# A change to a kernel

A Trainium2 kernel in raw Bass. Each change is traced through the code before it is run; then its result is given, and at the end why.

## The inputs

From the reference program:

~~~python
D_MODEL = 1024
BATCH = 1
SEQ = 1024
DEPTH = 1
MEM_LEN = 256
CONV_CH = D_MODEL // 4
CONV_K = 3
DIFF_HEADS = 4
DIFF_QK_DIM = D_MODEL // 16
DIFF_V_DIM = 2 * DIFF_QK_DIM
MEM_HEADS = 4
MEM_HEAD_DIM = D_MODEL // 16
DIFF_QK_TOTAL = DIFF_HEADS * 2 * DIFF_QK_DIM
DIFF_V_TOTAL = DIFF_HEADS * DIFF_V_DIM
MEM_TOTAL = MEM_HEADS * MEM_HEAD_DIM
IN_WIDTH = 3 * CONV_CH + 2 * DIFF_QK_TOTAL + DIFF_V_TOTAL + MEM_TOTAL
MIX_WIDTH = CONV_CH + DIFF_V_TOTAL + MEM_TOTAL
IN_SPLITS = (CONV_CH, 2 * CONV_CH, 3 * CONV_CH,
             3 * CONV_CH + DIFF_QK_TOTAL,
             3 * CONV_CH + 2 * DIFF_QK_TOTAL,
             3 * CONV_CH + 2 * DIFF_QK_TOTAL + DIFF_V_TOTAL)
N_BUCKETS = 32
MAX_DISTANCE = 128
Q_BLOCK = 128
N_EXPERTS = 32
TOP_K = 4
D_EXPERT = D_MODEL
SWIGLU_ALPHA = 1.702
SWIGLU_LIMIT = 7.0
EXPERT_BLOCK = 128
EPS = 1e-5
NEG = -1e30
kernel_name = "hymba_conv_diffattn_mem_moe_block"
_drawn_inputs = setup_inputs
def setup_inputs(seed: int = 0) -> dict:
    key = jax.random.key(seed)
    ks = jax.random.split(key, 20)
    f32 = jnp.float32
    L, D = DEPTH, D_MODEL
    nrm = lambda k, shape, s: jax.random.normal(k, shape, f32) * s
    gain = lambda k, shape: 1.0 + 0.01 * jax.random.normal(k, shape, f32)
    return {
        "x": jax.random.normal(ks[0], (BATCH, SEQ, D), f32),
        "mem": jax.random.normal(ks[1], (BATCH, MEM_LEN, D), f32),
        "rel_bias": nrm(ks[2], (N_BUCKETS, DIFF_HEADS), 0.5),
        "attn_norm_g": gain(ks[3], (L, D)),
        "w_mix_in": nrm(ks[4], (L, D, IN_WIDTH), D ** -0.5),
        "conv_w": nrm(ks[5], (L, CONV_K, CONV_CH), CONV_K ** -0.5),
        "lambda_qk": nrm(ks[6], (L, 4, DIFF_QK_DIM), 0.1),
        "diff_subln_g": gain(ks[7], (L, DIFF_V_DIM)),
        "mem_norm_g": gain(ks[8], (L, D)),
        "w_mem_kv": nrm(ks[9], (L, D, 2 * MEM_TOTAL), D ** -0.5),
        "w_mix_out": nrm(ks[10], (L, MIX_WIDTH, D), MIX_WIDTH ** -0.5),
        "ffn_norm_g": gain(ks[11], (L, D)),
        "router_w": nrm(ks[12], (L, D, N_EXPERTS), D ** -0.5),
        "router_b": nrm(ks[13], (L, N_EXPERTS), 0.01),
        "w_gate_up": nrm(ks[14], (L, N_EXPERTS, D, 2 * D_EXPERT), D ** -0.5),
        "b_gate_up": nrm(ks[15], (L, N_EXPERTS, 2 * D_EXPERT), 0.01),
        "w_down": nrm(ks[16], (L, N_EXPERTS, D_EXPERT, D), D_EXPERT ** -0.5),
        "b_down": nrm(ks[17], (L, N_EXPERTS, D), 0.01),
        "final_norm_g": gain(ks[18], (D,)),
    }
def setup_inputs(seed=0):
    import zlib
    import numpy as np
    out = dict(_drawn_inputs(seed))
    spreads = {}
    factors = {'diff_subln_g': 19.639,
     'mem_norm_g': 23.475,
     'b_gate_up': 34.859,
     'b_down': 118.953,
     'final_norm_g': 193.134,
     'ffn_norm_g': 5.739,
     'router_b': 19.197}
    for name, (base, spread) in spreads.items():
        noise = np.random.default_rng([zlib.crc32(name.encode()), seed]).standard_normal(out[name].shape)
        drawn = base * np.exp(spread * noise) if base else spread * noise
        out[name] = __import__('jax').numpy.asarray(drawn.astype(out[name].dtype))
    for name, factor in factors.items():
        out[name] = (out[name] * factor).astype(out[name].dtype)
    return out
~~~

## The kernel

This version passes the check below. Parts that the changes do not touch are left out, as marked.

~~~python
import math
from contextlib import ExitStack
import numpy as np
import concourse.bass as bass
from concourse import mybir
f32 = mybir.dt.float32
bf16 = mybir.dt.bfloat16
i32 = mybir.dt.int32
u32 = mybir.dt.uint32
ALU = mybir.AluOpType
ACT = mybir.ActivationFunctionType
AX = mybir.AxisListType
P = 128
D = 1024
S = 1024
KD = D // P
NT = S // P
HALF = 512
MEM = 256
HEADS = 4
QK = 64
VD = 128
UW = 256
EXPERTS = 32
TOPK = 4
BUCKETS = 32
MAX_DISTANCE = 128
EPS = 1e-5
NEG = -1e30
LAM_INIT = 0.8 - 0.6 * math.exp(-0.3 * 0)
ALPHA = 1.702
LIMIT = 7.0
SCALE = QK ** -0.5
SLOTS = 12
PHASE1_SLOTS = 4
GU_UNITS = 8
DOWN_UNITS = 4
CAP = 384
BLOCKS = CAP // P
MAX_ITEMS = EXPERTS + S * TOPK // CAP
ENTRIES = MAX_ITEMS + 2
SIZES = [64, 96, 128, 160, 192, 224, 256, 320, 384]
LIST = EXPERTS * S
LIST_PAD = P
ROWS = S + P
LINE = S + P
def distance_one_hot():
    n = np.arange(S - 1, -1, -1, dtype=np.int32)
    exact = BUCKETS // 2
    nf = np.maximum(n, 1).astype(np.float32)
    large = exact + (np.log(nf / np.float32(exact)) / np.float32(math.log(MAX_DISTANCE / exact))
                     * np.float32(BUCKETS - exact)).astype(np.int32)
    bucket = np.where(n < exact, n, np.minimum(large, BUCKETS - 1))
    return (np.arange(BUCKETS)[:, None] == bucket[None, :]).astype(np.float32)
def hymba_kernel(nc, a, out):
    ctx = ExitStack()
    with ctx:
        def sb(name, shape, dt=f32):
            return ctx.enter_context(nc.sbuf_tensor(name, shape, dt))
        def sem(name):
            return ctx.enter_context(nc.semaphore(name))
        line_d = nc.dram_tensor("bias_line", (HEADS, LINE), f32, kind="Internal").ap()
        h_d = nc.dram_tensor("normed_rows", (ROWS, D), f32, kind="Internal").ap()
        acc_d = nc.dram_tensor("residual_rows", (ROWS, D), f32, kind="Internal").ap()
        list_d = nc.dram_tensor("expert_lists", (LIST + LIST_PAD, 2), f32, kind="Internal").ap()
# ... lines 66 to 68 left out
        r_bias = sb("region_bias", [P, 4096])
        r_mem = sb("region_mem", [P, 3072])
        work = sb("work", [P, 6144])
        def slot(s):
            return ring[:, s, :].rearrange("p (k c) -> p k c", k=KD)
# ... lines 74 to 86 left out
        wk = work[:, :].rearrange("p (s n) -> p s n", n=1024)
        xg = r_v[:, 0:BLOCKS * D].rearrange("p (b n) -> p b n", b=BLOCKS)
        xT = r_bias[:, 0:KD * CAP].rearrange("p (k t) -> p k t", k=KD)
        actT = r_mem[:, 0:KD * CAP].rearrange("p (k t) -> p k t", k=KD)
        flat_mix = mixT[:, :, :].rearrange("p k t -> p (k t)")
        yT = flat_mix[:, 0:KD * CAP].rearrange("p (k t) -> p k t", k=KD)
        y_rows = flat_mix[:, KD * CAP:KD * CAP + BLOCKS * D].rearrange("p (b n) -> p b n", b=BLOCKS)
# ... lines 94 to 96 left out
        ident = sb("ident", [P, P])
        tri = sb("tri", [P, P], bf16)
        ones_b = sb("ones_b", [P, P], bf16)
        vecs = sb("vecs", [30, P])
        vecT = sb("vecT", [P, 30])
        attn_g, mem_g, ffn_g = (vecT[:, 8 * n:8 * n + 8] for n in range(3))
        taps = vecT[:, 24:30]
# ... lines 104 to 137 left out
        e_rstd = sb("e_rstd", [P, NT])
        h2T = wk[:, 5, :].rearrange("p (k t) -> p k t", k=KD)
# ... lines 140 to 163 left out
        table = sb("table", [4, 64], i32)
        idx_next = sb("idx_next", [P, BLOCKS, 2])
        idx_now = sb("idx_now", [P, BLOCKS, 2])
        idx_last = sb("idx_last", [P, BLOCKS, 2])
        nothing = sb("nothing", [1, 2 * BLOCKS, 16])
        ps = ctx.enter_context(nc.psum_tensor("ps", [P, 8, 512], f32))
        names = (
# ... lines 171 to 178 left out
            "units_used", "gate_ready", "gate_read", "sig_ready", "up_ready", "up_read", "act_ready",
            "down_ready", "yT_act", "yT_dve", "xT_ps", "xT_act", "xT_dve", "idx_in", "idx_moved", "bias_now",
# ... lines 181 to 184 left out
        s_gather = [sem(f"gathered{b}") for b in range(BLOCKS)]
        s_scatter = [sem(f"scattered{b}") for b in range(BLOCKS)]
        s_yps = [sem(f"y_ps{b}") for b in range(BLOCKS)]
        s_yact = [sem(f"y_act{b}") for b in range(BLOCKS)]
        s_ydve = [sem(f"y_dve{b}") for b in range(BLOCKS)]
        s_final = [sem(f"final_in{n}") for n in range(4)]
# ... lines 191 to 233 left out
        def group_source(g):
            bank = ps[:, g % 8, :]
            kind = groups[g][1]
            if kind in ("v", "km", "vm"):
                return bank.rearrange("p (a n) -> p a n", a=2)
            return {"line": bank[0:HEADS, :], "bdn": bank[:, 0:256]}.get(kind, bank)
        NG = len(groups)
        first_of = {kind: min(g for g in range(NG) if groups[g][1] == kind) for kind in ("line", "bgu", "rev")}
        conv_ready = max(g for g in range(NG) if groups[g][0] in (0, 1, 2))
        block = ctx.enter_context(nc.Block())
        @block.sync
        def _(sp):
            x_v = a["x"][0]
            mem_v = a["mem"][0]
            def load_x(t):
                if t >= 4:
                    sp.wait_ge(s["x_turned"], t - 3)
                src = x_v[P * t:P * t + P, :] if t < NT else mem_v[P * (t - NT):P * (t - NT) + P, :]
                sp.dma_start(wk[:, t % 4, :], src).then_inc(s_x[t % 4], 16)
            def load_unit(n):
                if n >= PHASE1_SLOTS:
                    last = max(g for g in range(NG) if groups[g][0] == n - PHASE1_SLOTS)
                    sp.wait_ge(s["proj_done"], last + 1)
                sp.dma_start(slot(n % PHASE1_SLOTS), units[n]).then_inc(s_w[n % PHASE1_SLOTS], 16)
            sp.dma_start(wk[:, 0, :], x_v[0:P, :]).then_inc(s_x[0], 16)
            for n, name in enumerate(("attn_norm_g", "mem_norm_g", "ffn_norm_g")):
                sp.dma_start(vecs[8 * n:8 * n + 8, :], a[name][0].rearrange("(k p) -> k p", p=P)).then_inc(s["vecs_in"], 16)
            sp.dma_start(vecs[24:30, :], a["conv_w"][0].rearrange("t (c p) -> (t c) p", p=P)).then_inc(s["vecs_in"], 16)
            for t in range(1, 4):
# ... lines 263 to 292 left out
            for i in range(NT + 1):
# ... lines 294 to 307 left out
            def unit_source(e, u):
                if u < GU_UNITS:
                    col = D * (u % 2) + UW * (u // 2)
                    w = w_gu
                else:
                    col = UW * (u - GU_UNITS)
                    w = w_dn
                return w[:, bass.ds(e, 1), :, col:col + UW].rearrange("p e k n -> p (e k) n")
# ... lines 316 to 320 left out
            with sp.Fori(0, MAX_ITEMS) as k:
                here = sp.value_load(table[2:3, bass.ds(k + 2, 1)], min_val=0, max_val=CAP + 1)
                with sp.If(here > 0):
                    e = sp.value_load(table[0:1, bass.ds(k + 2, 1)], min_val=0, max_val=EXPERTS - 1)
                    for u in range(SLOTS):
                        sp.wait_ge(s["units_used"], k * SLOTS + (u + 1))
                        sp.dma_start(slot(u), unit_source(e, u)).then_inc(s_w[u], 16)
            for b in range(BLOCKS):
                sp.wait_ge(s_scatter[b], 16 * (MAX_ITEMS + 2))
            for t in range(NT):
                if t >= 4:
# ... lines 332 to 344 left out
        def _(pool):
# ... lines 346 to 388 left out
            def load_list(entry):
                first = pool.value_load(table[1:2, entry], min_val=0, max_val=LIST + LIST_PAD - CAP)
                pool.dma_start(idx_next[:, :, :], list_d[bass.ds(first, CAP), :].rearrange("(b p) two -> p b two", p=P))\
                    .then_inc(s["idx_in"], 16)
            def gather(entry):
                size = pool.value_load(table[2:3, entry], min_val=0, max_val=CAP + 1)
                for b in range(BLOCKS):
                    with pool.If(size > P * b + 1):
                        pool.indirect_dma_start(
                            xg[:, b, :], None, h_d[:, :],
                            bass.IndirectOffsetOnAxis(ap=idx_next.bitcast(i32)[:, b, 0:1], axis=0)).then_inc(s_gather[b], 16)
                    with pool.Else():
                        pool.dma_start(nothing[0:1, 2 * b, :], ident[0:1, 0:16]).then_inc(s_gather[b], 16)
# ... lines 402 to 406 left out
            pool.tensor_copy(idx_now[:, :, :], idx_next[:, :, :]).then_inc(s["idx_moved"], 1)
            with pool.Fori(0, MAX_ITEMS + 1) as it:
                size_now = pool.value_load(table[2:3, bass.ds(it + 1, 1)], min_val=0, max_val=CAP + 1)
                size_last = pool.value_load(table[2:3, bass.ds(it, 1)], min_val=0, max_val=CAP + 1)
                with pool.If(size_now > 0):
                    for b in range(BLOCKS):
                        pool.wait_ge(s_gather[b], it * 16 + 16)
                    pool.wait_ge(s["idx_moved"], it + 1)
                    load_list(bass.ds(it + 2, 1))
                    pool.wait_ge(s["xT_ps"], it * KD + KD)
                    pool.wait_ge(s["idx_in"], it * 16 + 32)
                    gather(bass.ds(it + 2, 1))
                for b in range(BLOCKS):
# ... lines 420 to 441 left out
                    pool.tensor_copy(idx_now[:, :, :], idx_next[:, :, :]).then_inc(s["idx_moved"], 1)
        @block.tensor
        def _(pe):
            def mm(o, l, r, first, last):
                return pe.matmul(o, l, r, start=first, stop=last)
            pe.wait_ge(s["ident_made"], 1)
            pe.wait_ge(s["vecs_in"], 64)
            pe.transpose(ps[:, 0, 0:30], vecs[:, :], ident[0:30, 0:30]).then_inc(s["vecT_ps"], 1)
            for t in range(10):
                pe.wait_ge(s["x_normed"], t + 1)
                if t == 0:
                    pe.wait_ge(s["vecT_made"], 1)
                if t in (4, 8):
                    pe.wait_ge(s["h_act"], t)
# ... lines 456 to 534 left out
            NU = NT * HEADS
# ... lines 536 to 619 left out
            pe.wait_ge(s["tab_f"], 1)
            pe.transpose(ps[0:4, 5, 0:64], table_f[:, :], ident[0:64, 0:64]).then_inc(s["tab_ps"], 1)
            pe.wait_ge(s["tab_made"], 1)
            def turn_rows(done):
                for b in range(BLOCKS):
                    pe.wait_ge(s_gather[b], done * 16 + 16)
                for k in range(KD):
                    if k >= 2:
                        pe.wait_ge(s["xT_act"] if k % 2 == 0 else s["xT_dve"], done * 4 + k // 2)
                    for b in range(BLOCKS):
                        last = pe.transpose(ps[:, 6 + k % 2, P * b:P * b + P], xg[:, b, P * k:P * k + P], ident[:, :])
                    last.then_inc(s["xT_ps"], 1)
            def up_products(it, n):
                pe.wait_ge(s["xT_act"], it * 4 + 4)
                pe.wait_ge(s["xT_dve"], it * 4 + 4)
                for j in range(KD):
                    for bank, side, read, ready in ((j % 2, 0, "gate_read", "gate_ready"), (2 + j % 2, 1, "up_read", "up_ready")):
                        u = 2 * (j // 2) + side
                        if j % 2 == 0:
                            pe.wait_ge(s_w[u], it * 16 + (80 if u < PHASE1_SLOTS else 16))
                        pe.wait_ge(s[read], it * 8 + 1 + max(j - 1, 0))
                        for k in range(KD):
                            last = mm(ps[:, bank, 0:n], slot(u)[:, k, P * (j % 2):P * (j % 2) + P], xT[:, k, 0:n], k == 0, k == KD - 1)
                        last.then_inc(s[ready], 1)
                    if j % 2:
                        pe.wait_ge(s["up_ready"], it * 8 + (j + 1))
                        pe.sem_inc(s["units_used"], 2)
            def down_products(it, n):
                pe.wait_ge(s["act_ready"], it * 8 + 9)
                for m in range(KD):
                    u = GU_UNITS + m // 2
                    if m % 2 == 0:
                        pe.wait_ge(s_w[u], it * 16 + 16)
                    pe.wait_ge(s["yT_act"] if m % 2 == 0 else s["yT_dve"], it * 4 + 1 + m // 2)
                    for k in range(KD):
                        last = mm(ps[:, 4 + m % 2, 0:n], slot(u)[:, k, P * (m % 2):P * (m % 2) + P], actT[:, k, 0:n], k == 0, k == KD - 1)
                    last.then_inc(s["down_ready"], 1)
                    if m % 2:
                        pe.wait_ge(s["down_ready"], it * 8 + (m + 1))
                        pe.sem_inc(s["units_used"], 1)
            turn_rows(0)
            with pe.Fori(0, MAX_ITEMS + 1) as it:
                size_last = pe.value_load(table[2:3, bass.ds(it, 1)], min_val=0, max_val=CAP + 1)
                kind_now = pe.value_load(table[3:4, bass.ds(it + 1, 1)], min_val=0, max_val=len(SIZES))
                for c, n in enumerate(SIZES):
                    with pe.If(kind_now == c + 1):
                        up_products(it, n)
                for b in range(BLOCKS):
                    with pe.If(size_last > P * b + 1):
                        pe.wait_ge(s["yT_act"], it * 4 + 1)
                        pe.wait_ge(s["yT_dve"], it * 4 + 1)
                        for half in range(2):
                            if b == 0:
                                pe.wait_ge(s["xT_act"] if half == 0 else s["xT_dve"], it * 4 + 4)
                            else:
                                pe.wait_ge(s_yact[b - 1] if half == 0 else s_ydve[b - 1], it + 1)
                            for m in range(4):
                                last = pe.transpose(ps[:, 6 + half, P * m:P * m + P], yT[:, 4 * half + m, P * b:P * b + P], ident[:, :])
                            last.then_inc(s_yps[b], 1)
                    with pe.Else():
                        pe.drain().then_inc(s_yps[b], 2)
                with pe.If(kind_now > 0):
                    for b in range(BLOCKS):
                        pe.wait_ge(s_yact[b], it + 1)
                        pe.wait_ge(s_ydve[b], it + 1)
                    turn_rows(it + 1)
                for c, n in enumerate(SIZES):
                    with pe.If(kind_now == c + 1):
                        down_products(it, n)
        @block.scalar
        def _(act):
# ... lines 691 to 728 left out
            NU = NT * HEADS
# ... lines 730 to 758 left out
            for i in range(NT + 1):
# ... lines 760 to 763 left out
                if i >= 1:
# ... lines 765 to 772 left out
                    for k in range(4):
                        last = act.activation(h2T[:, k, :], ps[:, 5, P * k:P * k + P], ACT.Identity, scale=ffn_g[:, k:k + 1])
                    last.then_inc(s["e_hT_act"], 1)
# ... lines 776 to 779 left out
            def xT_part(done):
                for k in range(0, KD, 2):
                    act.wait_ge(s["xT_ps"], done * 8 + (k + 1))
                    act.activation(xT[:, k, :], ps[:, 6, 0:CAP], ACT.Identity, scale=ffn_g[:, k:k + 1]).then_inc(s["xT_act"], 1)
            def gate_sigmoids(it, n):
                for j in range(KD):
                    act.wait_ge(s["gate_read"], it * 8 + 1 + (j + 1))
                    act.wait_ge(s["act_ready"], it * 8 + 1 + max(j - 1, 0))
                    act.activation(sig_b[:, j % 2, 0:n], gate_b[:, j % 2, 0:n], ACT.Sigmoid, scale=ALPHA).then_inc(s["sig_ready"], 1)
            def down_part(it, n):
                act.wait_ge(s["bias_now"], it * 2 + 2)
                for m in range(0, KD, 2):
                    act.wait_ge(s["down_ready"], it * 8 + (m + 1))
                    act.activation(yT[:, m, 0:n], ps[:, 4, 0:n], ACT.Identity, bias=b_now[:, 16 + m:17 + m]).then_inc(s["yT_act"], 1)
            xT_part(0)
            act.sem_inc(s["sig_ready"], 1)
            act.sem_inc(s["yT_act"], 1)
            with act.Fori(0, MAX_ITEMS + 1) as it:
                size_last = act.value_load(table[2:3, bass.ds(it, 1)], min_val=0, max_val=CAP + 1)
                kind_now = act.value_load(table[3:4, bass.ds(it + 1, 1)], min_val=0, max_val=len(SIZES))
                for c, n in enumerate(SIZES):
                    with act.If(kind_now == c + 1):
                        gate_sigmoids(it, n)
                for b in range(BLOCKS):
                    with act.If(size_last > P * b + 1):
                        act.wait_ge(s_yps[b], it * 2 + 1)
                        act.wait_ge(s["idx_moved"], it + 1)
                        act.wait_ge(s_scatter[b], it * 16 + 16)
                        act.activation(y_rows[:, b, 0:512], ps[:, 6, :], ACT.Copy, scale=idx_last[:, b, 1:2]).then_inc(s_yact[b], 1)
                    with act.Else():
                        act.drain().then_inc(s_yact[b], 1)
                with act.If(kind_now > 0):
                    xT_part(it + 1)
                for c, n in enumerate(SIZES):
                    with act.If(kind_now == c + 1):
                        down_part(it, n)
# ... lines 816 to 821 left out
        def _(dve):
            chain = [0]
            def link(ins):
                chain[0] += 1
                ins.then_inc(s["dve_chain"], 1)
                dve.wait_ge(s["dve_chain"], chain[0])
            dve.wait_ge(s["vecT_ps"], 1)
            dve.tensor_copy(vecT[:, :], ps[:, 0, 0:30]).then_inc(s["vecT_made"], 1)
            dve.wait_ge(s["vecT_made"], 1)
            for t in range(10):
                dve.wait_ge(s["x_std"], t + 1)
# ... lines 833 to 892 left out
            NU = NT * HEADS
# ... lines 894 to 920 left out
            def norm_heads(i):
                ov = o_all[:, i, :].rearrange("p (h n) -> p h n", h=HEADS)
                link(dve.tensor_tensor(ov, ov, o_rs[:, HEADS * i:HEADS * i + HEADS].unsqueeze(2).broadcast_to((P, HEADS, VD)), ALU.mult))
                dve.tensor_tensor(ov, ov, sub_g[:, :].unsqueeze(1).broadcast_to((P, HEADS, VD)), ALU.mult).then_inc(s["e_y"], 1)
            def ranks_read(j):
                dve.wait_ge(s["e_rank"], j + 1)
                dve.tensor_copy(place[:, :], ps[:, 4, 0:EXPERTS]).then_inc(s["e_rank_read"], 1)
                dve.wait_ge(s["e_rank_read"], j + 1)
            norm_heads(0)
            dve.wait_ge(s["consts_made"], 1)
            for i in range(NT + 2):
                if i < NT:
# ... lines 933 to 945 left out
                    dve.tensor_scalar(wk[:, 2 + i % 2, :], wk[:, i % 2, :], e_rstd[:, i:i + 1], None, ALU.mult).then_inc(s["e_xn"], 1)
# ... lines 947 to 950 left out
                    for k in range(4, 8):
                        last = dve.tensor_scalar(h2T[:, k, :], ps[:, 6, P * (k - 4):P * (k - 4) + P], ffn_g[:, k:k + 1], None, ALU.mult)
                    last.then_inc(s["e_hT_dve"], 1)
                    dve.wait_ge(s["e_log"], j + 1)
                    dve.tensor_tensor(logits[:, :], ps[:, 7, 0:EXPERTS], router_b[:, :], ALU.add).then_inc(s["e_log_read"], 1)
                    dve.wait_ge(s["e_log_read"], j + 1)
                    link(dve.max(top8[:, :], logits[:, :]))
# ... lines 958 to 1012 left out
            dve.wait_ge(s["tab_ps"], 1)
            dve.tensor_copy(table[:, :], ps[0:4, 5, 0:64]).then_inc(s["tab_made"], 1)
            dve.wait_ge(s["tab_made"], 1)
            def xT_part(done):
                for k in range(1, KD, 2):
                    dve.wait_ge(s["xT_ps"], done * 8 + (k + 1))
                    dve.tensor_scalar(xT[:, k, :], ps[:, 7, 0:CAP], ffn_g[:, k:k + 1], None, ALU.mult).then_inc(s["xT_dve"], 1)
            def activations(it, n):
                dve.wait_ge(s["bias_now"], it * 2 + 2)
                for j in range(KD + 1):
                    if j < KD:
                        g, u = gate_b[:, j % 2, 0:n], up_b[:, j % 2, 0:n]
                        dve.wait_ge(s["gate_ready"], it * 8 + (j + 1))
                        dve.wait_ge(s["sig_ready"], it * 8 + 1 + max(j - 1, 0))
                        dve.wait_ge(s["act_ready"], it * 8 + 1 + max(j - 1, 0))
                        dve.tensor_scalar(g, ps[:, j % 2, 0:n], b_now[:, j:j + 1], LIMIT, ALU.add, ALU.min).then_inc(s["gate_read"], 1)
                        dve.wait_ge(s["up_ready"], it * 8 + (j + 1))
                        dve.tensor_scalar(u, ps[:, 2 + j % 2, 0:n], b_now[:, 8 + j:9 + j], LIMIT + 1.0, ALU.add, ALU.min).then_inc(s["up_read"], 1)
                    if j >= 1:
                        m = j - 1
                        g, u, sg = gate_b[:, m % 2, 0:n], up_b[:, m % 2, 0:n], sig_b[:, m % 2, 0:n]
                        dve.wait_ge(s["sig_ready"], it * 8 + 1 + j)
                        dve.wait_ge(s["up_read"], it * 8 + 1 + j)
                        dve.tensor_tensor(sg, g, sg, ALU.mult).then_inc(s["silu"], 1)
                        dve.wait_ge(s["silu"], it * 8 + j)
                        dve.scalar_tensor_tensor(out=actT[:, m, 0:n], in0=u, scalar=1.0 - LIMIT, in1=sg, op0=ALU.max, op1=ALU.mult)\
                            .then_inc(s["act_ready"], 1)
            def down_part(it, n):
                for m in range(1, KD, 2):
                    dve.wait_ge(s["down_ready"], it * 8 + (m + 1))
                    dve.tensor_scalar(yT[:, m, 0:n], ps[:, 5, 0:n], b_now[:, 16 + m:17 + m], None, ALU.add).then_inc(s["yT_dve"], 1)
            xT_part(0)
            for name in ("gate_read", "up_read", "act_ready", "yT_dve"):
                dve.sem_inc(s[name], 1)
            with dve.Fori(0, MAX_ITEMS + 1) as it:
                size_last = dve.value_load(table[2:3, bass.ds(it, 1)], min_val=0, max_val=CAP + 1)
                kind_now = dve.value_load(table[3:4, bass.ds(it + 1, 1)], min_val=0, max_val=len(SIZES))
                with dve.If(kind_now > 0):
                    e = dve.value_load(table[0:1, bass.ds(it + 1, 1)], min_val=0, max_val=EXPERTS - 1)
                    dve.wait_ge(s["yT_act"], it * 4 + 1)
                    dve.wait_ge(s["yT_dve"], it * 4 + 1)
                    dve.tensor_copy(b_now[:, 0:16], bguT[:, bass.ds(e, 1), :].rearrange("p e m -> p (e m)")).then_inc(s["bias_now"], 1)
                    dve.tensor_copy(b_now[:, 16:24], bdnT[:, bass.ds(e, 1), :].rearrange("p e m -> p (e m)")).then_inc(s["bias_now"], 1)
                for c, n in enumerate(SIZES):
                    with dve.If(kind_now == c + 1):
                        activations(it, n)
                for b in range(BLOCKS):
                    with dve.If(size_last > P * b + 1):
                        dve.wait_ge(s_yps[b], it * 2 + 2)
                        dve.wait_ge(s["idx_moved"], it + 1)
                        dve.wait_ge(s_scatter[b], it * 16 + 16)
                        dve.tensor_scalar(y_rows[:, b, 512:1024], ps[:, 7, :], idx_last[:, b, 1:2], None, ALU.mult).then_inc(s_ydve[b], 1)
                    with dve.Else():
                        dve.drain().then_inc(s_ydve[b], 1)
                with dve.If(kind_now > 0):
                    xT_part(it + 1)
                for c, n in enumerate(SIZES):
                    with dve.If(kind_now == c + 1):
                        down_part(it, n)
# ... lines 1072 to 1077 left out
_INS = ["x", "mem", "rel_bias", "attn_norm_g", "w_mix_in", "conv_w", "lambda_qk", "diff_subln_g", "mem_norm_g",
        "w_mem_kv", "w_mix_out", "ffn_norm_g", "router_w", "router_b", "w_gate_up", "b_gate_up", "w_down", "b_down",
        "final_norm_g"]
def kernel(**inputs):
# ... lines 1082 to 1088 left out
    for key, value in arrays.items():
        aps[key[3:]] = nc.dram_tensor(key, value.shape, mybir.dt.from_np(value.dtype), kind="ExternalInput").ap()
    out = nc.dram_tensor("out_rows", (1, S, D), f32, kind="ExternalOutput").ap()
# ... lines 1092 to 1095 left out
~~~

## The check

Each version is built for the chip and then run in the instruction-level simulator with its race detector on. The run must end, and the outputs must be finite and agree with the reference within bounds. A version can fail by a data race, a semaphore race, a deadlock, NaN or inf, wrong values, a read of memory that it has not written, or a refusal by the build. The simulator fills memory that was never written with NaN and refuses most reads of bytes that still belong to an earlier tile.

## Change 1, to the kernel above

~~~diff
--- before.py
+++ after.py
@@ -39,7 +39,7 @@
 BLOCKS = CAP // P
 MAX_ITEMS = EXPERTS + S * TOPK // CAP
 ENTRIES = MAX_ITEMS + 2
-SIZES = [64, 96, 128, 160, 192, 224, 256, 320, 384]
+SIZES = [128, 160, 192, 224, 256, 320, 384]
 LIST = EXPERTS * S
 LIST_PAD = P
 ROWS = S + P
@@ -97,10 +97,11 @@
         ident = sb("ident", [P, P])
         tri = sb("tri", [P, P], bf16)
         ones_b = sb("ones_b", [P, P], bf16)
-        vecs = sb("vecs", [30, P])
-        vecT = sb("vecT", [P, 30])
-        attn_g, mem_g, ffn_g = (vecT[:, 8 * n:8 * n + 8] for n in range(3))
-        taps = vecT[:, 24:30]
+        vecs = sb("vecs", [22, P])
+        vecT = sb("vecT", [P, 22])
+        attn_g, mem_g = (vecT[:, 8 * n:8 * n + 8] for n in range(2))
+        ffn_g = r_bias[:, 0:D]
+        taps = vecT[:, 16:22]
         lam_in = r_mem[:, 0:4 * QK]
         lam = sb("lam", [P, 8])
         sub_g = sb("sub_g", [P, VD])
@@ -176,8 +177,8 @@
             "e_y", "e_oT", "e_oT_act", "e_mix", "e_x2", "e_x2_sq", "e_xn", "e_hT", "e_hT_act", "e_hT_dve",
             "e_log", "e_log_read", "e_chosen", "e_exp", "e_rank", "e_rank_read", "e_dest", "x2_out", "xn_out0",
             "listed", "lam_exp", "pool_waited", "silu", "xn_out1", "listed_f", "tab_f", "tab_ps", "tab_made",
-            "units_used", "gate_ready", "gate_read", "sig_ready", "up_ready", "up_read", "act_ready",
-            "down_ready", "yT_act", "yT_dve", "xT_ps", "xT_act", "xT_dve", "idx_in", "idx_moved", "bias_now",
+            "gain_in", "gate_ready", "gate_read", "sig_ready", "up_ready", "up_read", "act_ready",
+            "down_ready", "yT_act", "yT_dve", "idx_in", "idx_moved", "bias_now",
         )
         s = {n: sem(n) for n in names}
         s_x = [sem(f"x_in{n}") for n in range(4)]
@@ -187,6 +188,9 @@
         s_yps = [sem(f"y_ps{b}") for b in range(BLOCKS)]
         s_yact = [sem(f"y_act{b}") for b in range(BLOCKS)]
         s_ydve = [sem(f"y_dve{b}") for b in range(BLOCKS)]
+        s_xps = [sem(f"x_ps{b}") for b in range(BLOCKS)]
+        s_xact = [sem(f"x_act{b}") for b in range(BLOCKS)]
+        s_xdve = [sem(f"x_dve{b}") for b in range(BLOCKS)]
         s_final = [sem(f"final_in{n}") for n in range(4)]
         s_fout = [sem(f"final_out{n}") for n in range(4)]
         s_gf = sem("final_gain_in")
@@ -240,6 +244,15 @@
         NG = len(groups)
         first_of = {kind: min(g for g in range(NG) if groups[g][1] == kind) for kind in ("line", "bgu", "rev")}
         conv_ready = max(g for g in range(NG) if groups[g][0] in (0, 1, 2))
+        def for_size(eng, kind, body, low=0, high=len(SIZES)):
+            if high - low == 1:
+                body(SIZES[low])
+                return
+            mid = (low + high) // 2
+            with eng.If(kind < mid + 1):
+                for_size(eng, kind, body, low, mid)
+            with eng.Else():
+                for_size(eng, kind, body, mid, high)
         block = ctx.enter_context(nc.Block())
         @block.sync
         def _(sp):
@@ -256,9 +269,9 @@
                     sp.wait_ge(s["proj_done"], last + 1)
                 sp.dma_start(slot(n % PHASE1_SLOTS), units[n]).then_inc(s_w[n % PHASE1_SLOTS], 16)
             sp.dma_start(wk[:, 0, :], x_v[0:P, :]).then_inc(s_x[0], 16)
-            for n, name in enumerate(("attn_norm_g", "mem_norm_g", "ffn_norm_g")):
+            for n, name in enumerate(("attn_norm_g", "mem_norm_g")):
                 sp.dma_start(vecs[8 * n:8 * n + 8, :], a[name][0].rearrange("(k p) -> k p", p=P)).then_inc(s["vecs_in"], 16)
-            sp.dma_start(vecs[24:30, :], a["conv_w"][0].rearrange("t (c p) -> (t c) p", p=P)).then_inc(s["vecs_in"], 16)
+            sp.dma_start(vecs[16:22, :], a["conv_w"][0].rearrange("t (c p) -> (t c) p", p=P)).then_inc(s["vecs_in"], 16)
             for t in range(1, 4):
                 load_x(t)
             load_unit(0)
@@ -290,6 +303,7 @@
                 load_unit(n)
             sp.wait_ge(s["ds_diff"], NT * HEADS)
             sp.wait_ge(s["ds_av"], NT * HEADS)
+            sp.dma_start(ffn_g, a["ffn_norm_g"][0].partition_broadcast(P)).then_inc(s["gain_in"], 16)
             for i in range(NT + 1):
                 if i < NT:
                     if i >= 2:
@@ -323,7 +337,10 @@
                 with sp.If(here > 0):
                     e = sp.value_load(table[0:1, bass.ds(k + 2, 1)], min_val=0, max_val=EXPERTS - 1)
                     for u in range(SLOTS):
-                        sp.wait_ge(s["units_used"], k * SLOTS + (u + 1))
+                        if u < GU_UNITS:
+                            sp.wait_ge(s["gate_ready"] if u % 2 == 0 else s["up_ready"], k * 8 + (2 * (u // 2) + 2))
+                        else:
+                            sp.wait_ge(s["down_ready"], k * 8 + (2 * (u - GU_UNITS) + 2))
                         sp.dma_start(slot(u), unit_source(e, u)).then_inc(s_w[u], 16)
             for b in range(BLOCKS):
                 sp.wait_ge(s_scatter[b], 16 * (MAX_ITEMS + 2))
@@ -413,7 +430,8 @@
                         pool.wait_ge(s_gather[b], it * 16 + 16)
                     pool.wait_ge(s["idx_moved"], it + 1)
                     load_list(bass.ds(it + 2, 1))
-                    pool.wait_ge(s["xT_ps"], it * KD + KD)
+                    for b in range(BLOCKS):
+                        pool.wait_ge(s_xps[b], it * 2 + 2)
                     pool.wait_ge(s["idx_in"], it * 16 + 32)
                     gather(bass.ds(it + 2, 1))
                 for b in range(BLOCKS):
@@ -445,8 +463,8 @@
             def mm(o, l, r, first, last):
                 return pe.matmul(o, l, r, start=first, stop=last)
             pe.wait_ge(s["ident_made"], 1)
-            pe.wait_ge(s["vecs_in"], 64)
-            pe.transpose(ps[:, 0, 0:30], vecs[:, :], ident[0:30, 0:30]).then_inc(s["vecT_ps"], 1)
+            pe.wait_ge(s["vecs_in"], 48)
+            pe.transpose(ps[:, 0, 0:22], vecs[:, :], ident[0:22, 0:22]).then_inc(s["vecT_ps"], 1)
             for t in range(10):
                 pe.wait_ge(s["x_normed"], t + 1)
                 if t == 0:
@@ -620,18 +638,48 @@
             pe.wait_ge(s["tab_f"], 1)
             pe.transpose(ps[0:4, 5, 0:64], table_f[:, :], ident[0:64, 0:64]).then_inc(s["tab_ps"], 1)
             pe.wait_ge(s["tab_made"], 1)
-            def turn_rows(done):
+            def turn_x(done, size):
                 for b in range(BLOCKS):
-                    pe.wait_ge(s_gather[b], done * 16 + 16)
-                for k in range(KD):
-                    if k >= 2:
-                        pe.wait_ge(s["xT_act"] if k % 2 == 0 else s["xT_dve"], done * 4 + k // 2)
-                    for b in range(BLOCKS):
-                        last = pe.transpose(ps[:, 6 + k % 2, P * b:P * b + P], xg[:, b, P * k:P * k + P], ident[:, :])
-                    last.then_inc(s["xT_ps"], 1)
+                    with pe.If(size > P * b + 1):
+                        pe.wait_ge(s_gather[b], done * 16 + 16)
+                        bank = 4 if b % 2 == 0 else 6
+                        if b == 2:
+                            pe.wait_ge(s_xact[0], done + 1)
+                            pe.wait_ge(s_xdve[0], done + 1)
+                        elif not isinstance(done, int):
+                            for c in ((1,) if b == 0 else (0, 2)):
+                                pe.wait_ge(s_yact[c], done)
+                                pe.wait_ge(s_ydve[c], done)
+                        for half in range(2):
+                            for k in range(4):
+                                last = pe.transpose(ps[:, bank + half, P * k:P * k + P],
+                                                    xg[:, b, HALF * half + P * k:HALF * half + P * k + P], ident[:, :])
+                            last.then_inc(s_xps[b], 1)
+                    with pe.Else():
+                        pe.sem_inc(s_xps[b], 2)
+            def turn_y(it, size):
+                for b in range(BLOCKS):
+                    with pe.If(size > P * b + 1):
+                        bank = 6 if b % 2 == 0 else 4
+                        if b == 0:
+                            pe.wait_ge(s["yT_act"], it * 4 + 1)
+                            pe.wait_ge(s["yT_dve"], it * 4 + 1)
+                            for c in range(BLOCKS):
+                                pe.wait_ge(s_xact[c], it + 1)
+                                pe.wait_ge(s_xdve[c], it + 1)
+                        if b == 2:
+                            pe.wait_ge(s_yact[0], it + 1)
+                            pe.wait_ge(s_ydve[0], it + 1)
+                        for half in range(2):
+                            for m in range(4):
+                                last = pe.transpose(ps[:, bank + half, P * m:P * m + P], yT[:, 4 * half + m, P * b:P * b + P], ident[:, :])
+                            last.then_inc(s_yps[b], 1)
+                    with pe.Else():
+                        pe.sem_inc(s_yps[b], 2)
             def up_products(it, n):
-                pe.wait_ge(s["xT_act"], it * 4 + 4)
-                pe.wait_ge(s["xT_dve"], it * 4 + 4)
+                for b in range(-(-n // P)):
+                    pe.wait_ge(s_xact[b], it + 1)
+                    pe.wait_ge(s_xdve[b], it + 1)
                 for j in range(KD):
                     for bank, side, read, ready in ((j % 2, 0, "gate_read", "gate_ready"), (2 + j % 2, 1, "up_read", "up_ready")):
                         u = 2 * (j // 2) + side
@@ -641,51 +689,38 @@
                         for k in range(KD):
                             last = mm(ps[:, bank, 0:n], slot(u)[:, k, P * (j % 2):P * (j % 2) + P], xT[:, k, 0:n], k == 0, k == KD - 1)
                         last.then_inc(s[ready], 1)
-                    if j % 2:
-                        pe.wait_ge(s["up_ready"], it * 8 + (j + 1))
-                        pe.sem_inc(s["units_used"], 2)
             def down_products(it, n):
-                pe.wait_ge(s["act_ready"], it * 8 + 9)
+                for c in range(BLOCKS):
+                    pe.wait_ge(s_xact[c], it + 2)
+                    pe.wait_ge(s_xdve[c], it + 2)
+                    pe.wait_ge(s_yact[c], it + 1)
+                    pe.wait_ge(s_ydve[c], it + 1)
                 for m in range(KD):
                     u = GU_UNITS + m // 2
                     if m % 2 == 0:
                         pe.wait_ge(s_w[u], it * 16 + 16)
                     pe.wait_ge(s["yT_act"] if m % 2 == 0 else s["yT_dve"], it * 4 + 1 + m // 2)
                     for k in range(KD):
+                        if m == 0 and k in (0, 6, 7):
+                            pe.wait_ge(s["act_ready"], it * 8 + 1 + (6 if k == 0 else k + 1))
                         last = mm(ps[:, 4 + m % 2, 0:n], slot(u)[:, k, P * (m % 2):P * (m % 2) + P], actT[:, k, 0:n], k == 0, k == KD - 1)
                     last.then_inc(s["down_ready"], 1)
-                    if m % 2:
-                        pe.wait_ge(s["down_ready"], it * 8 + (m + 1))
-                        pe.sem_inc(s["units_used"], 1)
-            turn_rows(0)
+            size_first = pe.value_load(table[2:3, 1:2], min_val=0, max_val=CAP + 1)
+            turn_x(0, size_first)
             with pe.Fori(0, MAX_ITEMS + 1) as it:
                 size_last = pe.value_load(table[2:3, bass.ds(it, 1)], min_val=0, max_val=CAP + 1)
+                size_next = pe.value_load(table[2:3, bass.ds(it + 2, 1)], min_val=0, max_val=CAP + 1)
                 kind_now = pe.value_load(table[3:4, bass.ds(it + 1, 1)], min_val=0, max_val=len(SIZES))
-                for c, n in enumerate(SIZES):
-                    with pe.If(kind_now == c + 1):
-                        up_products(it, n)
-                for b in range(BLOCKS):
-                    with pe.If(size_last > P * b + 1):
-                        pe.wait_ge(s["yT_act"], it * 4 + 1)
-                        pe.wait_ge(s["yT_dve"], it * 4 + 1)
-                        for half in range(2):
-                            if b == 0:
-                                pe.wait_ge(s["xT_act"] if half == 0 else s["xT_dve"], it * 4 + 4)
-                            else:
-                                pe.wait_ge(s_yact[b - 1] if half == 0 else s_ydve[b - 1], it + 1)
-                            for m in range(4):
-                                last = pe.transpose(ps[:, 6 + half, P * m:P * m + P], yT[:, 4 * half + m, P * b:P * b + P], ident[:, :])
-                            last.then_inc(s_yps[b], 1)
-                    with pe.Else():
-                        pe.drain().then_inc(s_yps[b], 2)
+                def item(n):
+                    up_products(it, n)
+                    turn_y(it, size_last)
+                    turn_x(it + 1, size_next)
+                    down_products(it, n)
                 with pe.If(kind_now > 0):
-                    for b in range(BLOCKS):
-                        pe.wait_ge(s_yact[b], it + 1)
-                        pe.wait_ge(s_ydve[b], it + 1)
-                    turn_rows(it + 1)
-                for c, n in enumerate(SIZES):
-                    with pe.If(kind_now == c + 1):
-                        down_products(it, n)
+                    for_size(pe, kind_now, item)
+                with pe.Else():
+                    with pe.If(size_last > 0):
+                        turn_y(it, size_last)
         @block.scalar
         def _(act):
             act.wait_ge(s["ident_made"], 2)
@@ -770,17 +805,29 @@
                     act.wait_ge(s["e_hT"], j + 1)
                     if j >= 1:
                         act.wait_ge(s["e_log"], j)
-                    for k in range(4):
-                        last = act.activation(h2T[:, k, :], ps[:, 5, P * k:P * k + P], ACT.Identity, scale=ffn_g[:, k:k + 1])
-                    last.then_inc(s["e_hT_act"], 1)
+                    act.activation(h2T[:, 0:4, :], ps[:, 5, :].rearrange("p (k t) -> p k t", t=P), ACT.Copy).then_inc(s["e_hT_act"], 1)
                     act.wait_ge(s["e_chosen"], j + 1)
                     act.activation(top_exp[:, :], top8[:, 0:TOPK], ACT.Exp, bias=top_neg[:, :], accum_out=top_sum[:, :]).then_inc(s["e_exp"], 1)
             act.preload_act_table(ACT.Sigmoid)
             act.wait_ge(s["tab_made"], 1)
-            def xT_part(done):
-                for k in range(0, KD, 2):
-                    act.wait_ge(s["xT_ps"], done * 8 + (k + 1))
-                    act.activation(xT[:, k, :], ps[:, 6, 0:CAP], ACT.Identity, scale=ffn_g[:, k:k + 1]).then_inc(s["xT_act"], 1)
+            def read_x(done, size):
+                for b in range(BLOCKS):
+                    with act.If(size > P * b + 1):
+                        act.wait_ge(s_xps[b], done * 2 + 1)
+                        act.activation(xT[:, 0:4, P * b:P * b + P], ps[:, 4 if b % 2 == 0 else 6, :].rearrange("p (k t) -> p k t", t=P),
+                                       ACT.Copy).then_inc(s_xact[b], 1)
+                    with act.Else():
+                        act.sem_inc(s_xact[b], 1)
+            def read_y(it, size):
+                for b in range(BLOCKS):
+                    with act.If(size > P * b + 1):
+                        act.wait_ge(s_yps[b], it * 2 + 1)
+                        act.wait_ge(s["idx_moved"], it + 1)
+                        act.wait_ge(s_scatter[b], it * 16 + 16)
+                        act.activation(y_rows[:, b, 0:512], ps[:, 6 if b % 2 == 0 else 4, :], ACT.Copy, scale=idx_last[:, b, 1:2])\
+                            .then_inc(s_yact[b], 1)
+                    with act.Else():
+                        act.sem_inc(s_yact[b], 1)
             def gate_sigmoids(it, n):
                 for j in range(KD):
                     act.wait_ge(s["gate_read"], it * 8 + 1 + (j + 1))
@@ -791,28 +838,24 @@
                 for m in range(0, KD, 2):
                     act.wait_ge(s["down_ready"], it * 8 + (m + 1))
                     act.activation(yT[:, m, 0:n], ps[:, 4, 0:n], ACT.Identity, bias=b_now[:, 16 + m:17 + m]).then_inc(s["yT_act"], 1)
-            xT_part(0)
+            size_first = act.value_load(table[2:3, 1:2], min_val=0, max_val=CAP + 1)
+            read_x(0, size_first)
             act.sem_inc(s["sig_ready"], 1)
             act.sem_inc(s["yT_act"], 1)
             with act.Fori(0, MAX_ITEMS + 1) as it:
                 size_last = act.value_load(table[2:3, bass.ds(it, 1)], min_val=0, max_val=CAP + 1)
+                size_next = act.value_load(table[2:3, bass.ds(it + 2, 1)], min_val=0, max_val=CAP + 1)
                 kind_now = act.value_load(table[3:4, bass.ds(it + 1, 1)], min_val=0, max_val=len(SIZES))
-                for c, n in enumerate(SIZES):
-                    with act.If(kind_now == c + 1):
-                        gate_sigmoids(it, n)
-                for b in range(BLOCKS):
-                    with act.If(size_last > P * b + 1):
-                        act.wait_ge(s_yps[b], it * 2 + 1)
-                        act.wait_ge(s["idx_moved"], it + 1)
-                        act.wait_ge(s_scatter[b], it * 16 + 16)
-                        act.activation(y_rows[:, b, 0:512], ps[:, 6, :], ACT.Copy, scale=idx_last[:, b, 1:2]).then_inc(s_yact[b], 1)
-                    with act.Else():
-                        act.drain().then_inc(s_yact[b], 1)
+                def item(n):
+                    gate_sigmoids(it, n)
+                    read_y(it, size_last)
+                    read_x(it + 1, size_next)
+                    down_part(it, n)
                 with act.If(kind_now > 0):
-                    xT_part(it + 1)
-                for c, n in enumerate(SIZES):
-                    with act.If(kind_now == c + 1):
-                        down_part(it, n)
+                    for_size(act, kind_now, item)
+                with act.Else():
+                    with act.If(size_last > 0):
+                        read_y(it, size_last)
             for t in range(NT):
                 act.wait_ge(s_final[t % 4], 16 * (t // 4 + 1))
                 act.activation(wk[:, 4, :], wk[:, t % 4, :], ACT.Square, accum_out=e_ssq[:, t:t + 1]).then_inc(s["act_chain"], 1)
@@ -826,7 +869,7 @@
                 ins.then_inc(s["dve_chain"], 1)
                 dve.wait_ge(s["dve_chain"], chain[0])
             dve.wait_ge(s["vecT_ps"], 1)
-            dve.tensor_copy(vecT[:, :], ps[:, 0, 0:30]).then_inc(s["vecT_made"], 1)
+            dve.tensor_copy(vecT[:, :], ps[:, 0, 0:22]).then_inc(s["vecT_made"], 1)
             dve.wait_ge(s["vecT_made"], 1)
             for t in range(10):
                 dve.wait_ge(s["x_std"], t + 1)
@@ -943,14 +986,15 @@
                         dve.wait_ge(s[f"xn_out{i % 2}"], 16 * (i // 2))
                         dve.wait_ge(s["e_hT"], i - 1)
                     dve.wait_ge(s["e_x2"], 2 * i + 2)
-                    dve.tensor_scalar(wk[:, 2 + i % 2, :], wk[:, i % 2, :], e_rstd[:, i:i + 1], None, ALU.mult).then_inc(s["e_xn"], 1)
+                    if i == 0:
+                        dve.wait_ge(s["gain_in"], 16)
+                    dve.scalar_tensor_tensor(out=wk[:, 2 + i % 2, :], in0=wk[:, i % 2, :], scalar=e_rstd[:, i:i + 1], in1=ffn_g,
+                                             op0=ALU.mult, op1=ALU.mult).then_inc(s["e_xn"], 1)
                     j = i
                     dve.wait_ge(s["e_hT"], j + 1)
                     if j >= 1:
                         dve.wait_ge(s["e_log"], j)
-                    for k in range(4, 8):
-                        last = dve.tensor_scalar(h2T[:, k, :], ps[:, 6, P * (k - 4):P * (k - 4) + P], ffn_g[:, k:k + 1], None, ALU.mult)
-                    last.then_inc(s["e_hT_dve"], 1)
+                    dve.tensor_copy(h2T[:, 4:8, :], ps[:, 6, :].rearrange("p (k t) -> p k t", t=P)).then_inc(s["e_hT_dve"], 1)
                     dve.wait_ge(s["e_log"], j + 1)
                     dve.tensor_tensor(logits[:, :], ps[:, 7, 0:EXPERTS], router_b[:, :], ALU.add).then_inc(s["e_log_read"], 1)
                     dve.wait_ge(s["e_log_read"], j + 1)
@@ -1013,10 +1057,24 @@
             dve.wait_ge(s["tab_ps"], 1)
             dve.tensor_copy(table[:, :], ps[0:4, 5, 0:64]).then_inc(s["tab_made"], 1)
             dve.wait_ge(s["tab_made"], 1)
-            def xT_part(done):
-                for k in range(1, KD, 2):
-                    dve.wait_ge(s["xT_ps"], done * 8 + (k + 1))
-                    dve.tensor_scalar(xT[:, k, :], ps[:, 7, 0:CAP], ffn_g[:, k:k + 1], None, ALU.mult).then_inc(s["xT_dve"], 1)
+            def read_x(done, size):
+                for b in range(BLOCKS):
+                    with dve.If(size > P * b + 1):
+                        dve.wait_ge(s_xps[b], done * 2 + 2)
+                        dve.tensor_copy(xT[:, 4:8, P * b:P * b + P], ps[:, 5 if b % 2 == 0 else 7, :].rearrange("p (k t) -> p k t", t=P))\
+                            .then_inc(s_xdve[b], 1)
+                    with dve.Else():
+                        dve.sem_inc(s_xdve[b], 1)
+            def read_y(it, size):
+                for b in range(BLOCKS):
+                    with dve.If(size > P * b + 1):
+                        dve.wait_ge(s_yps[b], it * 2 + 2)
+                        dve.wait_ge(s["idx_moved"], it + 1)
+                        dve.wait_ge(s_scatter[b], it * 16 + 16)
+                        dve.tensor_scalar(y_rows[:, b, 512:1024], ps[:, 7 if b % 2 == 0 else 5, :], idx_last[:, b, 1:2], None, ALU.mult)\
+                            .then_inc(s_ydve[b], 1)
+                    with dve.Else():
+                        dve.sem_inc(s_ydve[b], 1)
             def activations(it, n):
                 dve.wait_ge(s["bias_now"], it * 2 + 2)
                 for j in range(KD + 1):
@@ -1041,34 +1099,29 @@
                 for m in range(1, KD, 2):
                     dve.wait_ge(s["down_ready"], it * 8 + (m + 1))
                     dve.tensor_scalar(yT[:, m, 0:n], ps[:, 5, 0:n], b_now[:, 16 + m:17 + m], None, ALU.add).then_inc(s["yT_dve"], 1)
-            xT_part(0)
+            size_first = dve.value_load(table[2:3, 1:2], min_val=0, max_val=CAP + 1)
+            read_x(0, size_first)
             for name in ("gate_read", "up_read", "act_ready", "yT_dve"):
                 dve.sem_inc(s[name], 1)
             with dve.Fori(0, MAX_ITEMS + 1) as it:
                 size_last = dve.value_load(table[2:3, bass.ds(it, 1)], min_val=0, max_val=CAP + 1)
+                size_next = dve.value_load(table[2:3, bass.ds(it + 2, 1)], min_val=0, max_val=CAP + 1)
                 kind_now = dve.value_load(table[3:4, bass.ds(it + 1, 1)], min_val=0, max_val=len(SIZES))
+                e = dve.value_load(table[0:1, bass.ds(it + 1, 1)], min_val=0, max_val=EXPERTS - 1)
+                def item(n):
+                    activations(it, n)
+                    read_y(it, size_last)
+                    read_x(it + 1, size_next)
+                    down_part(it, n)
                 with dve.If(kind_now > 0):
-                    e = dve.value_load(table[0:1, bass.ds(it + 1, 1)], min_val=0, max_val=EXPERTS - 1)
                     dve.wait_ge(s["yT_act"], it * 4 + 1)
                     dve.wait_ge(s["yT_dve"], it * 4 + 1)
                     dve.tensor_copy(b_now[:, 0:16], bguT[:, bass.ds(e, 1), :].rearrange("p e m -> p (e m)")).then_inc(s["bias_now"], 1)
                     dve.tensor_copy(b_now[:, 16:24], bdnT[:, bass.ds(e, 1), :].rearrange("p e m -> p (e m)")).then_inc(s["bias_now"], 1)
-                for c, n in enumerate(SIZES):
-                    with dve.If(kind_now == c + 1):
-                        activations(it, n)
-                for b in range(BLOCKS):
-                    with dve.If(size_last > P * b + 1):
-                        dve.wait_ge(s_yps[b], it * 2 + 2)
-                        dve.wait_ge(s["idx_moved"], it + 1)
-                        dve.wait_ge(s_scatter[b], it * 16 + 16)
-                        dve.tensor_scalar(y_rows[:, b, 512:1024], ps[:, 7, :], idx_last[:, b, 1:2], None, ALU.mult).then_inc(s_ydve[b], 1)
-                    with dve.Else():
-                        dve.drain().then_inc(s_ydve[b], 1)
-                with dve.If(kind_now > 0):
-                    xT_part(it + 1)
-                for c, n in enumerate(SIZES):
-                    with dve.If(kind_now == c + 1):
-                        down_part(it, n)
+                    for_size(dve, kind_now, item)
+                with dve.Else():
+                    with dve.If(size_last > 0):
+                        read_y(it, size_last)
             dve.wait_ge(s_gf, 16)
             for t in range(NT):
                 dve.wait_ge(s_fsq, t + 1)
~~~

### Trace

1. The hunks in order.
- `SIZES` drops 64 and 96, leaving seven kinds.
- `vecs`/`vecT` shrink to 22, `taps` becomes columns 16:22, and `ffn_g` becomes `r_bias[:, 0:D]`.
- Semaphores `units_used`, `xT_ps`, `xT_act` and `xT_dve` go. `gain_in` and three-wide `s_xps`, `s_xact`, `s_xdve` come.
- `for_size` is a binary branch tree.
- SP makes three vector loads, adds a gain load, and waits for unit reuse on `gate_ready`/`up_ready`/`down_ready`.
- Pool waits on `s_xps`.
- PE gets `turn_x`, `turn_y`, new waits in both product routines, and a new loop body on banks 4 to 7.
- ACT and DVE get `read_x`, `read_y`, plain copies of h2T, a gain multiply, and a hoisted `e`.

2. The vector transpose. Three DMAs give `vecs_in` 48, and PE waits for 48. Rows 0:8, 8:16 and 16:22 are all written. The transpose fills `ps[:, 0, 0:22]` and DVE copies 22 columns. `attn_g`, `mem_g` and `taps` keep their meaning. These agree.

3. Does the gain land over live data in `r_bias`? SP waits `ds_diff` and `ds_av` at `NT * HEADS` = 32 before the load, and these counts mark all 32 attention units. Other views of the region are partly left out. DVE waits `gain_in` 16 at i = 0 before reading. Later `xT` overlays the same columns. ACT and DVE write it after `tab_made`, and DVE issues that after all eight gain multiplies and its own completed waits. Printed lines close it.

4. Is the gain applied once? `wk[:, 2 + i % 2, :]` now includes it, so both the h2T transposes and the rows sent to `h_d` carry it. The per-k scale disappears from h2T and from xT. The product is the same. In the h2T copies, `[P, 4, 128]` matches the rearranged bank. ACT reads bank 5 and DVE bank 6, as before. PSUM reads are legal on both engines by the Trainium skill's PSUM page.

5. Size kinds. `size` is count + 1, as `size > P * b + 1` and the maximum `CAP + 1` show. Counts 1 to 128 need one block, 129 to 256 two, 257 to 384 three. Every new n has `ceil(n/P)` equal to the blocks written: 128 gives 1, 160 gives 2, 320 gives 3. So `xT[:, k, 0:n]` was written. The tree starts with mid = 3: `kind < 4` covers kinds 1, 2, 3, the rest 4 to 7. The leaves match c + 1. The construction of the kind row is left out.

6. Unit reuse. For k = 0, u = 0: `gate_ready` >= 2 comes from the last gate matmul of j = 1, after both uses of slot 0. For u = 7: `up_ready` >= 8, j = 7. For u = 11: `down_ready` >= 8, m = 7. The skill's TensorE page has matmuls starting and ending in program order, so the last count covers earlier reads. None of these three counters starts at 1, so the bases agree.

7. PSUM banks on the first trip. `turn_x(0)`: b0 uses 4/5, b1 uses 6/7, b2 uses 4/5 after `s_xact[0]` and `s_xdve[0]` reach 1. The table in bank 5 was read before `tab_made`. At it = 0, `size_last` is 0, so `turn_y` only adds 2 to each `s_yps`. `turn_x(1)` b0 waits `s_yact[1]` >= 1, which the Else in `read_y` gives. Were the old x readers of 4/5 finished? `up_products` waited for every used block. That is ordered.

8. A middle trip, it = 5. `turn_y` b0 into 6/7 waits `yT_act`, `yT_dve` >= 21 and all `s_xact`, `s_xdve` >= 6. b1 into 4/5 follows those waits, which cover the down banks and x b2. b2 waits y b0. `turn_x(6)` b0 waits y b1 at 6; b1 waits y b0 and b2; b2 waits x b0 at 7. `down_products` waits x at 7 and y at 6 for all blocks before banks 4/5. Half 0 goes to ACT and half 1 to DVE in different banks, so the two readers never share one.

9. Removed waits in PE. The `up_ready` wait before `units_used` goes. Banks 0 to 3 remain guarded: at j = 2 `gate_read` must reach it*8 + 2, the read of j = 0, and j = 0 demands it*8 + 1, all earlier ones. For actT, k = 0 needs `act_ready` it*8 + 7, six slices; k = 6 needs 8; k = 7 needs 9. Each slice is complete when read. actT is rewritten only after DVE's own wait on `down_ready` of m = 7.

10. Can an Else `sem_inc` overtake an unfinished engine increment on one semaphore? The skill's PSUM page says sequencer operations do not wait for completion. For `s_xps[b]`, the previous transposes were read, and PE waited `s_xact` in `up_products` before the next `turn_x`. For `s_yps`, `down_products` waited all `s_yact` and `s_ydve`. For `s_xact` and `s_yact`, ACT passes `down_part`, which needs `down_ready`, issued after PE saw those counts. The first `read_x(0)` is ordered through `gate_read`, and DVE likewise through `gate_ready`. Increments are therefore ordered on every path.

11. Buffers. xT for the next item is written after `s_xps`, which follows all up matmuls in PE order. yT is overwritten after `down_ready`, which follows `turn_y`. xg is regathered after all `s_xps` reach it*2 + 2. A transposed part of yT beyond n holds earlier written bytes of `mixT`, as the block test allows. `b_now` is rewritten after both yT waits.

12. Deadlock. PE runs up, turn y, turn x, down; ACT and DVE run in the same order. `turn_x(it + 1)` needs `s_gather` it*16 + 32, which Pool issues after `s_xps` of it and `idx_moved` it + 1, neither depending on this trip's y. On the trip after the last item, say it = n, `turn_y` needs `s_xact` n + 1, which the Else in `read_x` for size 0 supplied. Later trips no longer raise `s_yact`. Whether Pool waits there is in lines left out; its test on the loaded `size_last` suggests the wait belongs to live blocks.

13. Hoisted loads. `e` is now loaded for empty entries with maximum 31, and `size_next` reaches column 42 + 2 = 44. The table has 64 columns, all copied, so the bytes exist. Whether empty entries keep the value range depends on the left-out table construction. It remains a residual risk without a printed failing line.

14. Semaphores grow by six net; operands are legal. The riskiest new access is `turn_x` b0 into banks 4/5, closed by `pe.wait_ge(s_yact[c], done)` and the yT waits in `turn_y`. The residual concerns are unprinted range limits and idle-trip Pool waits. No printed line reaches a fault, so the forecast is a pass.

Verdict before the run: it passes the check (chance of passing: 77 in 100).

### Result

The version passed the check.

## Why change 1 passed

A near version failed with a semaphore race:

~~~text
SemaphoreRace: PE (I-5719) increments semaphore 203:y_ps1 from 66 to 68 and is not ordered after Activation (I-7583)'s wait for it >= 65, which can be met by PE (I-5713) (incremented it to 65) and also by this update: on hardware the wait may pass after either.
~~~

From that version to this one:

~~~diff
--- before.py
+++ after.py
@@ -720,5 +720,6 @@
                     for_size(pe, kind_now, item)
                 with pe.Else():
-                    turn_y(it, size_last)
+                    with pe.If(size_last > 0):
+                        turn_y(it, size_last)
         @block.scalar
         def _(act):
@@ -854,5 +855,6 @@
                     for_size(act, kind_now, item)
                 with act.Else():
-                    read_y(it, size_last)
+                    with act.If(size_last > 0):
+                        read_y(it, size_last)
             for t in range(NT):
                 act.wait_ge(s_final[t % 4], 16 * (t // 4 + 1))
@@ -1119,5 +1121,6 @@
                     for_size(dve, kind_now, item)
                 with dve.Else():
-                    read_y(it, size_last)
+                    with dve.If(size_last > 0):
+                        read_y(it, size_last)
             dve.wait_ge(s_gf, 16)
             for t in range(NT):
~~~

The weak place is the tail of the 43-trip loop, once items have run out. In a live trip `down_products` makes PE wait `s_yact[c]` and `s_ydve[c]` at `it + 1`, so ACT and DVE have passed their `s_yps` waits before PE raises those counters again. A trip with `kind_now` 0 skips `down_products`, and with it that wait.

The near version called `turn_y` in every such trip. The message fits ACT's wait `it * 2 + 1` = 65 at `it` = 32. PE's two halves raise `y_ps1` to 65 and 66, and the 66 to 68 step is `pe.sem_inc(s_yps[b], 2)`, the only printed increment of that counter by 2, in the next, empty trip, which nothing orders after that wait.

`with pe.If(size_last > 0):` keeps the drain trip (item just finished) and silences every later one, so no PE increment of `s_yps` follows the drain trip. The ACT and DVE guards match: in those later trips `size_last` is 0, so an unguarded `read_y` would reach no wait and would only raise `s_yact` and `s_ydve` by bare increments.

The rule behind the message: an increment that could also meet a wait must be ordered after it or after the increments that the wait counted. The skill's PSUM page adds that sequencer semaphore operations do not wait for engine completion, so on a chip an early `sem_inc` could release ACT before the transposes land (not run).

The trace in hindsight. Step 12 came closest: "Later trips no longer raise `s_yact`" is true because of the nested guard, but the step does not name that guard or apply it to `s_yps`, where the near version failed.

Step 10 overreaches. "For `s_yps`, `down_products` waited all `s_yact` and `s_ydve`" holds for live trips only; a trip with `kind_now` 0 runs no `down_products`, so "Increments are therefore ordered on every path" does not follow from it. Its `s_xps` argument also omits Pool's wait at `it * 2 + 2`.

Step 3 ends "Printed lines close it" after stating that other views of `r_bias` are left out. Steps 5, 12 and 13 rest partly on left-out lines. The result settles these doubts, Pool's idle trips and the hoisted `e` range, for this simulator run.

To carry over. When empty branches keep semaphore counts level with bare increments, walk the trips after the last live item and check that each increment is ordered after the previous trip's wait or after the increments that wait counted, because the wait that did this may sit only in the live branch.
